# A change to a kernel

A Trainium2 kernel in raw Bass. Each change is traced through the code before it is run; then its result is given, and at the end why.

## The inputs

From the reference program:

~~~python
D_MODEL = 1024
BATCH = 1
SEQ = 512
DEPTH = 2
D_FF = 2816
EPS = 1e-6
FOURIER_GROUPS = 8
FOURIER_GROUP_DIM = 128
FOURIER_WIDTH = FOURIER_GROUPS * FOURIER_GROUP_DIM
DIL_PAIRS = ((128, 1), (512, 4), (2048, 16))
DIL_HEADS_PER_GROUP = 2
DIL_HEAD_DIM = 64
DIL_HEADS = DIL_HEADS_PER_GROUP * len(DIL_PAIRS)
DIL_WIDTH = DIL_HEADS * DIL_HEAD_DIM
DIL_OUT_WIDTH = DIL_HEADS_PER_GROUP * DIL_HEAD_DIM
DIFF_HEADS = 4
DIFF_HEAD_DIM = 64
DIFF_QK_WIDTH = DIFF_HEADS * 2 * DIFF_HEAD_DIM
DIFF_V_DIM = 2 * DIFF_HEAD_DIM
DIFF_V_WIDTH = DIFF_HEADS * DIFF_V_DIM
SUBLN_EPS = 1e-5
Q_BLOCK = 128
IN_WIDTH = FOURIER_WIDTH + 3 * DIL_WIDTH + 2 * DIFF_QK_WIDTH + DIFF_V_WIDTH
N_BRANCHES = 3
NUM_BUCKETS = 32
MAX_DISTANCE = 1024
N_BIAS_HEADS = DIL_HEADS + DIFF_HEADS
NEG_INF = -1e30
DEPTH_2 = 1
MEM_LEN = 256
ATTN_HEADS = 8
ATTN_KV_HEADS = 2
ATTN_HEAD_DIM = 64
ATTN_GROUP = ATTN_HEADS // ATTN_KV_HEADS
WINDOW = 128
ATTN_BLOCK = 128
ROPE_THETA = 10000.0
DN_HEADS = 4
def setup_inputs(seed=0):
    out = dict(first_inputs(seed))
    for name, value in second_inputs(seed + 1).items():
        if name != "x":
            out[name + "_2"] = value
    return out
def setup_inputs(seed=0):
    import zlib
    import numpy as np
    out = dict(_drawn_inputs(seed))
    spreads = {}
    factors = {'b_gate': 7.071,
     'g_dn_out_2': 4.432,
     'attn_sink_2': 8.0,
     'g_mix_post_2': 3.453,
     'g_cross_pre_2': 4.494,
     'g_mem_2': 2.917,
     'g_cross_post_2': 13.168,
     'g_ffn_pre_2': 11.047,
     'g_ffn_post_2': 22.847}
    for name, (base, spread) in spreads.items():
        noise = np.random.default_rng([zlib.crc32(name.encode()), seed]).standard_normal(out[name].shape)
        drawn = base * np.exp(spread * noise) if base else spread * noise
        out[name] = __import__('jax').numpy.asarray(drawn.astype(out[name].dtype))
    for name, factor in factors.items():
        out[name] = (out[name] * factor).astype(out[name].dtype)
    return out
~~~

## The kernel

This version passes the check below. Parts that the changes do not touch are left out, as marked.

~~~python
from contextlib import ExitStack, contextmanager
import numpy as np
import concourse.bass as bass
from concourse import mybir
F32 = mybir.dt.float32
F32R = mybir.dt.float32r
I32 = mybir.dt.int32
ALU = mybir.AluOpType
ACT = mybir.ActivationFunctionType
AX = mybir.AxisListType
ds = bass.ds
P = 128
S = 512
D = 1024
KT = D // P
LAYERS = 2
FF_PARTS = (6, 8, 8)
LANE_JOBS = 454
EPS = 1e-6
def tile(t, k, n=S):
    if isinstance(k, int):
        return t[:, k, 0:n]
    return t[:, ds(k, 1), 0:n].rearrange("p o n -> p (o n)")
class Count:
# ... lines 25 to 29 left out
    def now(self, key):
        value = self.n.get(key, self.first.get(key, 0))
        for reg, per in self.loops:
            if per.get(key, 0):
                value = reg * per[key] + value
        return value
    def up(self, key, by=1):
        self.n[key] = self.n.get(key, self.first.get(key, 0)) + by
        return by
    def next(self, key, by=1):
        self.up(key, by)
        return self.now(key)
    def take(self, key):
        value = self.now(key)
        self.up(key)
        return value
# ... lines 46 to 65 left out
DN_TILES = 12
# ... lines 67 to 157 left out
def ffn_jobs(gate, up, down):
    out, f0 = [], 0
    for n in FF_PARTS:
        cols = slice(f0 * P, (f0 + n) * P)
        pair = np.stack([weight_jobs(gate[:, cols]), weight_jobs(up[:, cols])], 1)
# ... lines 163 to 165 left out
def build(nc, jobs, x_in, small_in, mem_in, pos_in, rel_in, lam_in, dft_in, hot_in, eye_in,
          window_in, chunk_in, swap_in, rows8_in, out):
    NJ = jobs.shape[0]
    with ExitStack() as ctx:
        def sb(name, shape, dt=F32):
            return ctx.enter_context(nc.sbuf_tensor(name, shape, dt))
        def sem(name):
            return ctx.enter_context(nc.semaphore(name))
# ... lines 174 to 179 left out
        m_hi = sb("m_hi", [P, KT, S], F32R)
        m_lo = sb("m_lo", [P, KT, S], F32R)
        T = sb("T", [P, 8, S])
        gr, sg, ur, hf, xsq, acc, std = (T[:, i] for i in range(7))
        rs = sb("rs", [P, S])
        ones = sb("ones", [P, P])
        pt = sb("pt", [P, 30, S])
        tab = sb("tab", [P, BIAS_COLS])
        eye = sb("eye", [P, P])
        stats = sb("stats", [P, 416])
# ... lines 190 to 196 left out
        eps = sb("eps", [P, 3])
        banks = ctx.enter_context(nc.psum_tensor("ps", [P, 8, S], F32))
        ps = [banks[:, i] for i in range(8)]
        x_in_part = [sem(f"x_in_part{i}") for i in range(4)]
        raw_full = [[sem(f"raw_full{i}_half{half}") for half in range(2)] for i in range(2)]
        hi_done = [sem(f"hi_done{i}") for i in range(2)]
        job_half = [sem(f"job_half{i}") for i in range(2)]
        lo_done = [sem(f"lo_done{i}") for i in range(2)]
        job_done = [sem(f"job_done{i}") for i in range(2)]
        evac = [sem(f"evac{i}") for i in range(2)]
        names = """loaded setup_in mixer_in mem_loaded tile_squared par_ready vec_ready vec_stored tab_full
            silu_done h_done m_hi_done m_ready square_done acc_step u_hi_done u_ready stat_done std_done
            dve_step act_step out_done z_full z_act folded middle_full middle_copied pq_full q_copied y_done vt_full vt_done sc_full sc_free
            max_done exp_done prob_done tr_full tr_copied pv_full pv_copied ut_full ut_copied
            rows_full rows_copied mixw_exp mixw_done shares_stored shares_in oT_done total_done
# ... lines 212 to 218 stand in the diff
         max_done, exp_done, prob_done, tr_full, tr_copied, pv_full, pv_copied, ut_full, ut_copied,
         rows_full, rows_copied, mixw_exp, mixw_done, shares_stored, shares_in, oT_done, total_done,
# ... lines 221 to 227 stand in the diff
        FIRST |= {"lo0": 2, "lo1": 2, "rope_done": 2, "dn_copied": 2, "rows_copied": 2, "z_act": 2, "y_done": 2}
        JOB = {f"{k}{s}": 1 for k in ("job", "evac") for s in range(2)}
        PJOB = {**JOB, "lo0": 2, "lo1": 2}
        AJOB = {**JOB, "raw0": 16, "raw1": 16, "slot0": 1, "slot1": 1, "half0": 1, "half1": 1}
        flat = pt[:, :, :].rearrange("p a n -> p (a n)")
        ident = eye[:, 0:P]
        QB, KB, VB, QC, KC, VC = 8, 11, 14, 17, 21, 25
        OC_OF = (18, 19, 20, 16)
        MIX = 12
        MIX_PART = 14
# ... lines 238 to 264 left out
        AQ, AK, AV, DQ, DK, DV, AB, DG, AO = 0, 4, 5, 6, 10, 14, 18, 19, 24
# ... lines 266 to 271 left out
        ktok = tabt[:, 0:4]
        chunk = tabt[:, 4:8].rearrange("p a n -> p (a n)")
        rows8 = pt[0:8, 28:30].rearrange("p a n -> p (a n)")
# ... lines 275 to 278 left out
        gcol = stats[:, 96:128].rearrange("p (c r) -> p c r", c=4)
        bcol = stats[:, 128:160].rearrange("p (c r) -> p c r", c=4)
# ... lines 281 to 283 left out
        LANE = [[T[:, i] for i in range(7)], [pt[:, i] for i in range(6)] + [pt[:, 23]]]
        chunk_terms = (chunk_terms0, chunk_terms1)
        chunk_mm, chunk_dve, chunk_act = (chunk_mm0, chunk_mm1), (chunk_dve0, chunk_dve1), (chunk_act0, chunk_act1)
        turned, turn_copied = (turned0, turned1), (turn_copied0, turn_copied1)
        rows_in, decay_done = (rows_in0, rows_in1), (decay_done0, decay_done1)
        cross_full, own_full, own_done = (cross_full0, cross_full1), (own_full0, own_full1), (own_done0, own_done1)
# ... lines 290 to 295 stand in the diff
        g_rows = pt[0:8, AB]
        STAGES = 17
        TILE_OF = (AK, AQ, AQ + 1, AQ + 2, AQ + 3, AV, DQ, DQ + 1)
# ... lines 299 to 316 left out
        def four(t):
            return t.rearrange("p (h n) -> p h n", h=4)
# ... lines 319 to 323 left out
        def lane_bank(d, name):
            return ps[4 * d + ("level", "b2", "b0", "own").index(name)]
# ... lines 326 to 353 left out
        def _(pool):
# ... lines 355 to 365 left out
            def lane_decays(d, s):
# ... lines 367 to 373 left out
                pool.tensor_tensor(dk, g_row, g[:, :, None].broadcast_to([P, 4, P]), ALU.subtract).then_inc(pool_step, 1)
                pool.wait_ge(pool_step, 2 * s + d + 1)
                pool.tensor_tensor(dk, dk, incl_mask(d)[:, None, :].broadcast_to([P, 4, P]), ALU.add).then_inc(chunk_terms[d], 1)
            def lane_low(s):
                solved = 15 * s - (1 if s else 0)
                if s < 3:
                    for d in range(2):
                        lane_decays(d, s)
                    for d in range(2):
                        pool.wait_ge(decay_done[d], s + 2)
                        pool.tensor_tensor(beta_of[d], beta_of[d], LANE[d][5], ALU.mult).then_inc(weights_ready[d], 1)
                for d in range(2):
                    ch = s if d == 0 else 3 - s
                    cs = slice(ch * P, ch * P + P)
                    pool.wait_ge(chunk_mm[d], solved + 11)
                    pool.tensor_tensor(four(LANE[d][0]), pt[:, DV:DV + 4, cs],
                                       bcol[:, ch, 4 * d:4 * d + 4][:, :, None].broadcast_to([P, 4, P]), ALU.mult).then_inc(values_ready[d], 1)
                for d in range(2 if s < 3 else 0):
                    ch = s if d == 0 else 3 - s
                    cs = slice(ch * P, ch * P + P)
                    pool.wait_ge(chunk_mm[d], solved + 13)
# ... lines 395 to 400 stand in the diff
            if NJ % 2:
                for half in range(2):
# ... lines 403 to 405 left out
        def _(pe):
            c = Count(FIRST)
            for s in range(2):
                pe.sem_inc(job_done[s], 1)
                pe.sem_inc(job_half[s], 1)
            def job(s, hi, lo, ks=range(KT), ready=None, n=S, stat=False):
                pe.wait_ge(evac[s], c.take(f"evac{s}"))
# ... lines 413 to 546 left out
            def v_tiles(g):
                pe.wait_ge(vt_done, c.take("vt_done"))
                for r in range(4):
                    src = flat[:, (VB * S - 64 + r * P):(VB * S + 64 + r * P)] if g == 0 else tokens(r, pt[:, VB + g])
# ... lines 551 to 728 left out
            def window_attention():
# ... lines 730 to 748 left out
                for u in range(16):
# ... lines 750 to 754 left out
                    pe.wait_ge(tr_copied, c.take("tr_copied"))
# ... lines 756 to 762 left out
                    pe.wait_ge(pv_copied, c.take("pv_copied"))
                    for m in range(2):
                        for n, k in enumerate(keys):
                            mm = pe.matmul(ps[5][:, 64 * m:64 * m + 64], T[:, 4 + m, n * P:n * P + P], v[:, k, 64 * m:64 * m + 64],
                                           start=n == 0, stop=n == len(keys) - 1)
# ... lines 768 to 774 stand in the diff
                        pe.wait_ge(pv_copied, c.now("pv_copied"))
# ... lines 776 to 810 stand in the diff
                if h == 0:
                    pe.wait_ge(oT_done, c.now("oT_done") + 4)
                    c.up("oT_done", 4)
                pe.wait_ge(ut_copied, c.take("ut_copied"))
                for r in range(4):
                    mm = pe.transpose(ps[7][:, r * P:r * P + P], pt[:, AO + r, h * P:h * P + P], ident)
                mm.then_inc(ut_full, c.up("ut_full"))
            def new_part(d, m):
# ... lines 819 to 831 left out
                mm.then_inc(chunk_mm[d], c.up(f"mm{d}"))
# ... lines 833 to 843 left out
            def update(d, m):
                xtc, ac, b2 = LANE[d][2][:, 256:512], LANE[d][4][:, 0:256], lane_bank(d, "b2")
# ... lines 846 to 857 left out
                mm.then_inc(chunk_mm[d], c.up(f"mm{d}"))
            def lane_pe(d, step, stage):
                ch = step if d == 0 else 3 - step
                cs = slice(ch * P, ch * P + P)
                nt, sd, xx, xt, a1, dk, st = (four(t) for t in LANE[d])
                level, b0, own, b2 = (four(lane_bank(d, n)[:, :]) for n in ("level", "b0", "own", "b2"))
                def done(mm):
                    mm.then_inc(chunk_mm[d], c.up(f"mm{d}"))
# ... lines 866 to 871 left out
                def turn_next(d):
                    pe.wait_ge(next_ready[d], c.next(f"next{d}"))
                    for h in range(4):
                        mm = pe.transpose(four(lane_bank(d, "level")[:, :])[:, h], four(LANE[d][0])[:, h], ident)
                    mm.then_inc(next_full[d], c.up(f"turn_next{d}"))
                def queries_state(d):
                    at = (step if d == 0 else 3 - step) * P
                    for h in range(4):
# ... lines 880 to 892 stand in the diff
                        ready(2 if m == 1 and step else 1)
                        turn(d, m)
                        if d == 1:
                            for lane in range(2):
                                pe.wait_ge(turn_copied[lane], c.next(f"turn_copied{lane}"))
                                new_part(lane, m)
                    elif half == 0:
                        ready()
                        new_part(d, m)
                        if m == 3 and d == 1 and step:
# ... lines 903 to 908 stand in the diff
                            after = (ch + 1 if d == 0 else ch - 1) * P
                            keys_by(DK, slice(after, after + P))
                    else:
                        ready(2 if d == 0 and m == 2 and step else 1)
# ... lines 913 to 918 stand in the diff
                    for h in range(4):
                        mm = pe.matmul(b0[:, h], xt[:, h], nt[:, h], start=True, stop=True)
# ... lines 921 to 945 left out
            def value_job(k):
                s = k % 2
                for half in range(2):
                    pe.wait_ge(lo_done[s], c.next(f"lo{s}"))
                    w = half_of(half)
                    for t in range(2):
                        tok = slice(t * P, t * P + P)
                        bank = value_bank(t, half)
# ... lines 954 to 959 left out
            def cross():
                ready = (u_ready, c.now("u"))
                c.up("u", 8)
                def scores(h, q2):
                    if q2 == 0:
                        for s in range(2):
                            pe.wait_ge(evac[s], c.now(f"evac{s}"))
                    pe.wait_ge(sc_free, c.take("sc_free"))
                    for q in range(2):
                        qs = slice((2 * q2 + q) * P, (2 * q2 + q) * P + P)
                        for k in range(2):
                            mm = pe.matmul(ps[2][:, q * 256:q * 256 + 256], pt[:, 2 * h + k, qs], pt[:, 8 + 2 * h + k, 0:256],
                                           start=k == 0, stop=k == 1)
                    mm.then_inc(sc_full, c.up("sc_full"))
                scores(0, 0)
                pe.wait_ge(vm_done, 1)
                for h in range(4):
                    for q2 in range(2):
                        if q2:
                            scores(h, 1)
                        if h < 3:
                            job(q2, m_hi, m_lo)
                        else:
                            part_of_job(q2, u_hi, u_lo, range(6), ready)
                        pe.wait_ge(prob_done, c.next("prob"))
                        pe.wait_ge(tr_copied, c.take("tr_copied"))
                        for q in range(2):
                            for t in range(2):
                                mm = pe.transpose(ps[4][:, t * 256 + q * P:t * 256 + q * P + P], T[:, 0, q * 256 + t * P:q * 256 + t * P + P], ident)
                        mm.then_inc(tr_full, c.up("tr_full"))
                    if h < 3:
                        scores(h + 1, 0)
                    pe.wait_ge(tr_copied, c.now("tr_copied"))
                    pe.wait_ge(pv_copied, c.take("pv_copied"))
                    for f in range(2):
                        for t in range(2):
                            mm = pe.matmul(ps[5 + f][:, :], vm(2 * h + f, t), T[:, 2 + t], start=t == 0, stop=t == 1)
                    mm.then_inc(pv_full, c.up("pv_full"))
                for s in range(2):
                    part_of_job(s, u_hi, u_lo, range(6, KT), ready)
# ... lines 1000 to 1013 left out
        def _(act):
# ... lines 1015 to 1019 left out
            def split(s, half):
                if half == 0:
                    act.wait_ge(raw_full[s][0], c.next(f"raw{s}", 16))
                    act.wait_ge(job_half[s], c.take(f"half{s}"))
                else:
                    act.wait_ge(raw_full[s][1], c.now(f"raw{s}"))
                    act.wait_ge(job_done[s], c.take(f"slot{s}"))
                act.activation(w_hi[:, s, half_of(half)], raw[:, s, half_of(half)], ACT.Copy).then_inc(hi_done[s], 1)
            def pump(s):
                split(s, 0)
                split(s, 1)
# ... lines 1031 to 1049 left out
                act.activation(tile(m_hi, k), hf if src is None else src, ACT.Copy).then_inc(m_hi_done, c.up("m_hi"))
# ... lines 1051 to 1121 left out
                act.activation(tile(m_hi, g), T[:, 7 if g % 2 == 0 else 3], ACT.Copy).then_inc(m_hi_done, c.up("m_hi"))
# ... lines 1123 to 1151 left out
            def dense():
                def exps(u):
# ... lines 1154 to 1198 left out
                    act.activation(tile(m_hi, 1 + h), ps[7 - h % 2][:, :], ACT.Copy, scale=subln).then_inc(m_hi_done, c.up("m_hi"))
                    act.sem_inc(ut_copied, c.up("ut_copied"))
# ... lines 1201 to 1249 left out
            def step(ins):
                ins.then_inc(act_step, c.up("act"))
                act.wait_ge(act_step, c.now("act"))
# ... lines 1253 to 1359 left out
            def window_attention():
# ... lines 1361 to 1364 left out
                def exps(u):
# ... lines 1366 to 1373 left out
                def soft_rows():
                    act.wait_ge(row_terms, c.next("terms"))
# ... lines 1376 to 1378 left out
                    act.activation(e, e, ACT.Ln, bias=ones[0:8, 0:1]).then_inc(row_exps, c.up("exps"))
                exps(0)
                exps(1)
                for u in range(16):
# ... lines 1383 to 1385 left out
                    act.activation(T[:, 5, 0:n], ps[6][:, 0:n], ACT.Copy).then_inc(tr_copied, c.up("tr_copied"))
# ... lines 1387 to 1390 left out
                    if 0 < u <= DN_TILES:
                        act.wait_ge(conv_done, c.next("conv_done"))
                        act.activation(pt[:, DQ + u - 1], T[:, 6 + (u - 1) % 2], ACT.Silu).then_inc(conv_silu, c.up("conv"))
                    if u == 13:
                        soft_rows()
                    if u == 14:
                        act.activation(beta_rows, pt[32:40, AB], ACT.Sigmoid).then_inc(row_exps, c.up("exps"))
                        act.wait_ge(row_exps, c.now("exps"))
                        act.dma_start(rows_dram[8:16], beta_rows).then_inc(rows_stored, 16)
# ... lines 1400 to 1435 stand in the diff
                        if stage < 12:
                            ins = act.activation(LANE[d][2][:, 256:512], turn_bank(d, stage // 2), ACT.Copy)
                        else:
                            for rows in CORNERS:
                                ins = act.activation(four(LANE[d][3])[rows, :, rows], four(lane_bank(d, "b0")[:, :])[rows, :, rows], ACT.Copy)
                        ins.then_inc(turn_copied[d], c.up(f"turn_copied{d}"))
                        if stage == 2 and s < 3 and (s or d):
                            if s == 0:
                                act.wait_ge(rows_stored, 32)
                            for lane in range(2):
                                act.wait_ge(next_ready[lane], s + 1)
# ... lines 1447 to 1450 left out
                    elif stage == SOLVE:
                        act.wait_ge(chunk_mm[d], c.next(f"mm{d}", 13))
# ... lines 1453 to 1458 left out
                    if (s == 0 and stage == 0) or (s < 3 and stage == 10):
                        ends = decay_ends[d][(s + (stage > 0)) % 2]
                        act.wait_ge(chunk_terms[d], c.next(f"terms{d}"))
# ... lines 1462 to 1497 left out
            def cross():
                def values_out(h):
                    act.wait_ge(pv_full, c.next("pv_full"))
                    for f in range(2):
                        act.activation(tile(u_hi, 2 * h + f), ps[5 + f][:, :], ACT.Copy).then_inc(u_hi_done, c.up("u_hi"))
                for h in range(4):
                    pump(1)
                    for q2 in range(2):
                        act.wait_ge(max_done, c.next("max"))
                        for q in range(2):
                            ins = act.activation(T[:, 0, q * 256:q * 256 + 256], ps[2][:, q * 256:q * 256 + 256], ACT.Exp, scale=0.0625,
                                                 bias=stats[:, 48 + q:49 + q], accum_out=stats[:, 52 + q:53 + q])
                        ins.then_inc(exp_done, c.up("exp"))
                        if q2 == 0:
                            if h:
                                values_out(h - 1)
                            if h < 3:
                                pump(0)
                                skip(0)
                                skip(1)
                        act.wait_ge(tr_full, c.next("tr_full"))
                        act.activation(T[:, 2:4, q2 * 256:q2 * 256 + 256], ps[4][:, :].rearrange("p (t n) -> p t n", t=2), ACT.Copy).then_inc(tr_copied, c.up("tr_copied"))
                values_out(3)
# ... lines 1521 to 1552 left out
        def _(dve):
# ... lines 1554 to 1567 left out
            def step(ins):
                ins.then_inc(dve_step, c.up("dve"))
                dve.wait_ge(dve_step, c.now("dve"))
# ... lines 1571 to 1713 left out
            def mix_step(i):
                g = (i + 1) // 2
                dst = pt[:, MIX_PART + (g > 0)]
# ... lines 1717 to 1731 left out
                    dve.sem_inc(logits_ready, c.up("logits_ready"))
# ... lines 1733 to 1870 left out
            def second():
# ... lines 1872 to 1908 left out
                for part, n in enumerate(FF_PARTS):
# ... lines 1910 to 1918 left out
                    if part:
                        with c.loop(dve, 4, JOB if part == 1 else {**JOB, "square": 2, "acc": 2}) as i:
                            for s in range(2):
                                dve.wait_ge(job_done[s], c.next(f"job{s}"))
                                dst = tile(pt, i * 2 + s)
# ... lines 1924 to 1951 left out
            def window_attention():
# ... lines 1953 to 1990 left out
                    dve.tensor_scalar(z, z, 0.0, None, ALU.max).then_inc(row_terms, c.up("terms"))
                def sums_of(chunks):
                    for ch in chunks:
                        cs = slice(ch * P, ch * P + P)
# ... lines 1995 to 1998 left out
                def first_rows():
                    dve.wait_ge(row_exps, c.next("exps"))
                    dve.wait_ge(row_terms, c.now("terms"))
# ... lines 2002 to 2004 left out
                def last_rows():
# ... lines 2006 to 2008 left out
                    dve.scalar_tensor_tensor(out=g_rows, in0=back, scalar=small[0:8, FORWARD + 1:FORWARD + 2], in1=ahead,
                                             op0=ALU.mult, op1=ALU.add).then_inc(rows_step, c.up("rows_step"))
                logits(0)
                logits(1)
                for u in range(16):
# ... lines 2014 to 2019 left out
                    if u < DN_TILES:
                        convolution(u)
                    elif u < 15:
# ... lines 2023 to 2032 stand in the diff
                    dve.wait_ge(conv_silu, i - 1)
                tap = lambda t: small[:, CONV + 5 * i + t:CONV + 5 * i + t + 1]
                step(dve.tensor_scalar(dst, src, tap(2), None, ALU.mult))
                for t in (0, 1, 3, 4):
                    to, frm = (slice(2 - t, S), slice(0, S - 2 + t)) if t < 2 else (slice(0, S + 2 - t), slice(t - 2, S))
                    ins = dve.scalar_tensor_tensor(out=dst[:, to], in0=src[:, frm], scalar=tap(t), in1=dst[:, to], op0=ALU.mult, op1=ALU.add)
                    if t < 4:
# ... lines 2040 to 2067 stand in the diff
                dve.wait_ge(tab3_in, 16)
                def output_squares(r):
                    step(dve.tensor_tensor(T[:, 7], pt[:, AO + r], pt[:, AO + r], ALU.mult))
                    step(dve.tensor_reduce(stats[:, 4 * r:4 * r + 4], four(T[:, 7]), AX.X, ALU.add))
                for d, chunk_step, stage in lane_stages():
# ... lines 2073 to 2075 left out
                    if (d, chunk_step) == (1, 3) and stage in (6, 8):
                        for lane in range(2):
                            dve.wait_ge(chunk_dve[lane], c.now(f"cd{lane}"))
                        output_squares(2 if stage == 6 else 1)
                for d in range(2):
# ... lines 2081 to 2091 stand in the diff
                    if r:
                        key_out(r)
                for h in range(4):
                    dve.wait_ge(ut_full, UT_BEFORE + h + 1)
# ... lines 2096 to 2098 left out
                    dve.sem_inc(ut_copied, 1)
# ... lines 2100 to 2128 left out
            def key_out(j):
                dve.wait_ge(job_done[j % 2], c.next(f"job{j % 2}"))
                dve.tensor_copy(pt[:, 8 + j, 0:256], ps[j % 2][:, 0:256]).then_inc(evac[j % 2], c.up(f"evac{j % 2}"))
            def memory_out(j):
                dve.wait_ge(job_done[j % 2], c.next(f"job{j % 2}"))
                dve.tensor_tensor(pt[:, 8 + j, 0:256], ps[j % 2][:, 0:256], rs_mem[:, :], ALU.mult).then_inc(evac[j % 2], c.up(f"evac{j % 2}"))
            def lane_dve(d, s, stage):
                ch = s if d == 0 else 3 - s
                cs = slice(ch * P, ch * P + P)
                nt, sd, xx, xt, a1, dk, st = (four(t) for t in LANE[d])
                level, b0, own, b2 = (four(lane_bank(d, n)[:, :]) for n in ("level", "b0", "own", "b2"))
                per_head = lambda v: v[:, :, None].broadcast_to([P, 4, P])
                def products():
                    dve.wait_ge(chunk_mm[d], c.next(f"mm{d}"))
                def ready(ins):
                    ins.then_inc(chunk_dve[d], c.up(f"cd{d}"))
                first, second = CORNERS[d], CORNERS[1 - d]
# ... lines 2146 to 2155 stand in the diff
                elif stage < SOLVE:
                    m, half = divmod(stage, 2)
                    products()
                    if half == 0:
                        if m < 6:
                            ready(dve.tensor_tensor(LANE[d][4][:, 0:256].rearrange("p (b t n) -> p b t n", b=2, t=2), corner(new_at),
# ... lines 2162 to 2173 left out
                        ready(dve.tensor_scalar(xt[first, :, second], lane_bank(d, "b2")[first, 0:256].rearrange("p (h n) -> p h n", h=4),
                                                -1.0, None, ALU.mult))
# ... lines 2176 to 2200 left out
            def decays(d, s, g_row):
                g, dk = gcol[:, s if d == 0 else 3 - s, 4 * d:4 * d + 4], four(LANE[d][5])
                ends, last = decay_ends[d][s % 2], P - 1 if d == 0 else 0
                dve.wait_ge(chunk_dve[d], c.now(f"cd{d}"))
                dve.tensor_tensor(ends[:, 0:4], g_row[:, :, last], g, ALU.subtract)
                dve.tensor_copy(ends[:, 4:8], g_row[:, :, last])
                for h in range(4):
                    ins = dve.scalar_tensor_tensor(out=dk[:, h], in0=g_row[:, h], scalar=g[:, h:h + 1], in1=incl_mask(d),
                                                   op0=ALU.subtract, op1=ALU.add)
                ins.then_inc(chunk_terms[d], c.up(f"terms{d}"))
# ... lines 2211 to 2234 left out
            def outputs(d, s):
                ch = s if d == 0 else 3 - s
                o, b0, b1 = four(pt[:, AO + ch]), four(lane_bank(d, "b0")[:, :]), four(lane_bank(d, "own")[:, :])
# ... lines 2238 to 2248 left out
            def cross():
                def values_low(h):
                    for f in range(2):
                        dve.wait_ge(u_hi_done, c.next("u_hi"))
                        dve.tensor_tensor(tile(u_lo, 2 * h + f), ps[5 + f][:, :], tile(u_hi, 2 * h + f).bitcast(F32),
                                          ALU.subtract).then_inc(u_ready, c.up("u"))
                    dve.wait_ge(u_ready, c.now("u"))
                    dve.sem_inc(pv_copied, c.up("pv_copied"))
                for h in range(4):
                    for q2 in range(2):
                        dve.wait_ge(sc_full, c.next("sc_full"))
                        top, share = stats[:, 48:50], stats[:, 56:58]
                        step(dve.tensor_reduce(top, ps[2][:, :].rearrange("p (q n) -> p q n", q=2), AX.X, ALU.max, negate=True))
                        dve.tensor_scalar(top, top, 0.0625, None, ALU.mult).then_inc(max_done, c.up("max"))
                        dve.wait_ge(exp_done, c.next("exp"))
                        dve.sem_inc(sc_free, c.up("sc_free"))
                        step(dve.reciprocal(share, stats[:, 52:54]))
                        p = T[:, 0].rearrange("p (q n) -> p q n", q=2)
                        dve.tensor_tensor(p, p, share[:, :, None].broadcast_to([P, 2, 256]), ALU.mult).then_inc(prob_done, c.up("prob"))
                        if q2 == 0 and h:
                            values_low(h - 1)
                        if h < 3:
                            scaled(q2, pt[:, 2 * h + 2 + q2])
                values_low(3)
# ... lines 2273 to 2296 left out
def arrays_of(i):
# ... lines 2298 to 2309 left out
    heads = w[:, :512].reshape(D, 2, 4, 64).transpose(0, 2, 1, 3).reshape(D, 512)
# ... lines 2311 to 2361 left out
~~~

## The check

Each version is built for the chip and then run in the instruction-level simulator with its race detector on. The run must end, and the outputs must be finite and agree with the reference within bounds. A version can fail by a data race, a semaphore race, a deadlock, NaN or inf, wrong values, a read of memory that it has not written, or a refusal by the build. The simulator fills memory that was never written with NaN and refuses most reads of bytes that still belong to an earlier tile.

## Change 1, to the kernel above

~~~diff
--- before.py
+++ after.py
@@ -212,7 +212,7 @@
             x_done tab2_in rope_full rope_done conv_done conv_silu rows_step kq_ready bc_full chunk_mm0 chunk_mm1
             gain_squared gain_rooted angles_ready tables_ready tab3_in row_terms row_exps chunk_terms0 chunk_terms1
             chunk_dve0 chunk_dve1 chunk_act0 chunk_act1 turned0 turned1 turn_copied0 turn_copied1 rows_stored rows_in0 rows_in1
-            decay_done0 decay_done1 cross_full0 cross_full1 own_full0 own_full1 own_done0 own_done1 next_ready0 next_ready1 next_full0 next_full1 query_state0 query_state1 weights_ready0 weights_ready1 values_ready0 values_ready1 keys_ready0 keys_ready1 pool_step dn_full dn_copied vm_done diag_done rs_full inner_loops logits_ready"""
+            decay_done0 decay_done1 cross_full0 cross_full1 own_full0 own_full1 own_done0 own_done1 next_ready0 next_ready1 next_full0 next_full1 query_state0 query_state1 weights_ready0 weights_ready1 values_ready0 values_ready1 keys_ready0 keys_ready1 queries_squared norms_full corners_clear pool_step dn_full dn_copied vm_done diag_done rs_full inner_loops logits_ready"""
         (loaded, setup_in, mixer_in, mem_loaded, tile_squared, par_ready, vec_ready, vec_stored, tab_full,
          silu_done, h_done, m_hi_done, m_ready, square_done, acc_step, u_hi_done, u_ready, stat_done, std_done,
          dve_step, act_step, out_done, z_full, z_act, folded, middle_full, middle_copied, pq_full, q_copied, y_done, vt_full, vt_done, sc_full, sc_free,
@@ -221,7 +221,7 @@
          x_done, tab2_in, rope_full, rope_done, conv_done, conv_silu, rows_step, kq_ready, bc_full, chunk_mm0, chunk_mm1,
          gain_squared, gain_rooted, angles_ready, tables_ready, tab3_in, row_terms, row_exps, chunk_terms0, chunk_terms1,
          chunk_dve0, chunk_dve1, chunk_act0, chunk_act1, turned0, turned1, turn_copied0, turn_copied1, rows_stored, rows_in0, rows_in1,
-         decay_done0, decay_done1, cross_full0, cross_full1, own_full0, own_full1, own_done0, own_done1, next_ready0, next_ready1, next_full0, next_full1, query_state0, query_state1, weights_ready0, weights_ready1, values_ready0, values_ready1, keys_ready0, keys_ready1, pool_step, dn_full, dn_copied, vm_done, diag_done, rs_full, inner_loops, logits_ready) = [sem(n) for n in names.split()]
+         decay_done0, decay_done1, cross_full0, cross_full1, own_full0, own_full1, own_done0, own_done1, next_ready0, next_ready1, next_full0, next_full1, query_state0, query_state1, weights_ready0, weights_ready1, values_ready0, values_ready1, keys_ready0, keys_ready1, queries_squared, norms_full, corners_clear, pool_step, dn_full, dn_copied, vm_done, diag_done, rs_full, inner_loops, logits_ready) = [sem(n) for n in names.split()]
         FIRST = {k + str(i): 1 for k in ("job", "slot", "half", "evac") for i in range(2)}
         FIRST |= {k: 1 for k in ("q_copied", "vt_done", "sc_free", "tr_copied", "pv_copied",
                                  "ut_copied", "oT_done")}
@@ -290,6 +290,8 @@
         next_ready, next_full = (next_ready0, next_ready1), (next_full0, next_full1)
         query_state = (query_state0, query_state1)
         weights_ready, values_ready, keys_ready = (weights_ready0, weights_ready1), (values_ready0, values_ready1), (keys_ready0, keys_ready1)
+        key_sums, key_scales = stats[:, 16:32], stats[:, 48:64]
+        query_scales, query_squares = stats[:, 32:48], stats[:, 64:80]
         g_of, beta_of = [pt[:, 28], pt[:, 29]], [pt[:, AB], T[:, 7]]
         mem_squares = rs[:, :]
         beta_rows = T[0:8, 7]
@@ -395,6 +397,9 @@
                     pool.tensor_tensor(four(LANE[d][4]), ktok[:, :, cs],
                                        decay_ends[d][s % 2][:, 0:4][:, :, None].broadcast_to([P, 4, P]), ALU.mult).then_inc(keys_ready[d], 1)
             jobs_low(0, LANE_JOBS // 2)
+            for d in range(2):
+                pool.wait_ge(chunk_mm[d], 1)
+                pool.memset(LANE[d][3], 0.0).then_inc(corners_clear, 1)
             for s in range(4):
                 lane_low(s)
             jobs_low(LANE_JOBS // 2, NJ // 2)
@@ -768,7 +773,7 @@
                     mm.then_inc(pv_full, c.up("pv_full"))
                 free = c.now("ut_copied")
                 c.up("ut_copied", 4)
-                for f in range(4):
+                def outputs_turned(f):
                     if f != 1:
                         pe.wait_ge(ut_copied, free + max(f - 1, 0))
                     if f == 0:
@@ -776,35 +781,47 @@
                     for r in range(4):
                         mm = pe.transpose(ps[7 - f % 2][:, r * P:r * P + P], pt[:, AO + r, f * P:f * P + P], ident)
                     mm.then_inc(ut_full, c.up("ut_full"))
+                pe.wait_ge(conv_silu, DN_TILES)
+                for pair in range(2):
+                    for i in range(2 * pair, 2 * pair + 2):
+                        turn_tile(2 + i % 2, pt[:, DK + i])
+                    for f in range(2 * pair, 2 * pair + 2):
+                        outputs_turned(f)
+            def turn_tile(bank, src):
+                pe.wait_ge(dn_copied, c.take("dn_copied") - 1)
+                for r in range(4):
+                    mm = pe.transpose(ps[bank][:, r * P:r * P + P], src[:, r * P:r * P + P], ident)
+                mm.then_inc(dn_full, c.up("dn_full"))
             def delta_net():
-                pe.wait_ge(rows_step, c.next("rows_step", 1))
+                pe.wait_ge(rows_step, 1)
                 pe.wait_ge(row_exps, 2)
                 for r in range(4):
-                    pe.transpose(ps[5][:, r * 8:r * 8 + 8], g_rows[:, r * P:r * P + P], ident[0:8, 0:8])
+                    pe.transpose(ps[4][:, r * 8:r * 8 + 8], g_rows[:, r * P:r * P + P], ident[0:8, 0:8])
                 for r in range(4):
-                    mm = pe.transpose(ps[4][:, r * 8:r * 8 + 8], beta_rows[:, r * P:r * P + P], ident[0:8, 0:8])
+                    mm = pe.transpose(ps[4][:, 32 + r * 8:40 + r * 8], beta_rows[:, r * P:r * P + P], ident[0:8, 0:8])
                 mm.then_inc(bc_full, 1)
-                for i in range(8):
-                    pe.wait_ge(conv_silu, c.next("conv"))
-                    pe.wait_ge(dn_copied, c.take("dn_copied") - 1)
+                for h in range(4):
+                    pe.wait_ge(queries_squared, h + 1)
                     for r in range(4):
-                        mm = pe.transpose(ps[2 + i % 2][:, r * P:r * P + P], pt[:, DQ + i, r * P:r * P + P], ident)
-                    mm.then_inc(dn_full, c.up("dn_full"))
+                        mm = pe.matmul(ps[4][:, 64 + 4 * r + h:65 + 4 * r + h], T[:, h, r * P:r * P + P], ones[:, 0:1], start=True, stop=True)
+                mm.then_inc(norms_full, 1)
+                def cross(d, heads):
+                    cs = slice(0, P) if d == 0 else slice(3 * P, 4 * P)
+                    for h in heads:
+                        row = rows8[:, (4 * d + h) * P:(4 * d + h) * P + P]
+                        pe.matmul(four(lane_bank(d, "b0")[:, :])[:, h], row, g_rows[:, cs], start=True, stop=True)
+                        mm = pe.matmul(four(lane_bank(d, "b2")[:, :])[:, h], row, beta_rows[:, cs], start=True, stop=True)
+                    if heads[-1] == 3:
+                        mm.then_inc(cross_full[d], c.up(f"cross{d}"))
+                pe.wait_ge(evac[1], c.now("evac1"))
+                pe.wait_ge(dn_copied, c.now("dn_copied"))
+                cross(0, range(4))
+                pe.wait_ge(ut_copied, c.now("ut_copied"))
                 for i in range(4):
-                    pe.wait_ge(conv_silu, c.next("conv"))
-                    pe.wait_ge(dn_copied, c.take("dn_copied") - 1)
-                    for r in range(4):
-                        mm = pe.transpose(ps[2 + i % 2][:, r * P:r * P + P], pt[:, DV + i, r * P:r * P + P], ident)
-                    mm.then_inc(dn_full, c.up("dn_full"))
-                for i in range(8):
                     pe.wait_ge(kq_ready, c.next("kq"))
-                    pe.wait_ge(dn_copied, c.take("dn_copied") - 1)
-                    src = T[:, i] if i < 4 else ktok[:, i - 4]
-                    for r in range(4):
-                        mm = pe.transpose(ps[2 + i % 2][:, r * P:r * P + P], src[:, r * P:r * P + P], ident)
-                    mm.then_inc(dn_full, c.up("dn_full"))
+                    turn_tile((7, 3)[i % 2], ktok[:, i])
+                    cross(1, (i,))
                 pe.wait_ge(dn_copied, c.now("dn_copied"))
-                pe.wait_ge(rows_step, c.next("rows_step", 1))
                 for d, step, stage in lane_stages():
                     lane_pe(d, step, stage)
             def head_out(h):
@@ -880,13 +897,12 @@
                         mm = pe.matmul(four(lane_bank(d, "own")[:, :])[:, h], pt[:, DQ + h, at:at + P], four(LANE[d][6])[:, h], start=True, stop=True)
                     mm.then_inc(query_state[d], c.up(f"qs{d}"))
                 if stage == 0 and step == 0:
-                    for h in range(4):
-                        pe.matmul(b0[:, h], rows8[:, (4 * d + h) * P:(4 * d + h) * P + P], g_rows[:, cs], start=True, stop=True)
-                        mm = pe.matmul(b2[:, h], rows8[:, (4 * d + h) * P:(4 * d + h) * P + P], beta_rows[:, cs], start=True, stop=True)
-                    mm.then_inc(cross_full[d], c.up(f"cross{d}"))
                     keys_by(DK, cs)
                 elif stage == 1 and step == 0:
                     turn_next(d)
+                    if d == 1:
+                        for i in range(2):
+                            turn_tile((3, 7)[i], pt[:, DV + i])
                 elif 1 < stage < SOLVE:
                     m, half = divmod(stage, 2)
                     if half == 0 and m < 3:
@@ -903,6 +919,8 @@
                             ready()
                         turn(d, m)
                         if m == 3:
+                            if step == 0 and d == 0:
+                                pe.wait_ge(dn_copied, c.now("dn_copied"))
                             keys_by(DQ, cs)
                         elif m == 5 and step < 3:
                             pe.wait_ge(own_done[d], c.next(f"owned{d}"))
@@ -913,6 +931,9 @@
                         if m >= 3:
                             pe.wait_ge(turn_copied[d], c.next(f"turn_copied{d}"))
                         update(d, m)
+                        if (d, step, m) == (1, 0, 1):
+                            for i in range(2, 4):
+                                turn_tile((3, 7)[i % 2], pt[:, DV + i])
                 elif stage == SOLVE:
                     ready()
                     pe.wait_ge(values_ready[d], step + 1)
@@ -1400,36 +1421,45 @@
                     if u < 14:
                         exps(u + 2)
                 c.up("pv_full", 16)
-                for f in range(4):
-                    act.wait_ge(ut_full, c.next("ut_full"))
-                    if f == 0:
-                        act.dma_start(chunk, chunk_in).then_inc(tab3_in, 16)
-                    act.activation(tile(m_hi, f), ps[7 - f % 2][:, :], ACT.Copy).then_inc(m_hi_done, c.up("m_hi"))
+                act.wait_ge(rows_step, 1)
+                for pair in range(2):
+                    for i in range(2 * pair, 2 * pair + 2):
+                        turned_tile(2 + i % 2, ktok[:, i])
+                    for f in range(2 * pair, 2 * pair + 2):
+                        act.wait_ge(ut_full, c.next("ut_full"))
+                        if f == 0:
+                            act.dma_start(chunk, chunk_in).then_inc(tab3_in, 16)
+                        act.activation(tile(m_hi, f), ps[7 - f % 2][:, :], ACT.Copy).then_inc(m_hi_done, c.up("m_hi"))
                 c.up("m", 4)
+            def turned_tile(bank, dst):
+                act.wait_ge(dn_full, c.next("dn_full"))
+                act.activation(dst, ps[bank][:, :], ACT.Copy).then_inc(dn_copied, c.up("dn_copied"))
             def delta_net():
-                def to_tokens(i, dst):
-                    act.wait_ge(dn_full, c.next("dn_full"))
-                    act.activation(dst, ps[2 + i % 2][:, :], ACT.Copy).then_inc(dn_copied, c.up("dn_copied"))
-                act.wait_ge(rows_step, 1)
+                for h in range(4):
+                    act.activation(T[:, h], pt[:, DQ + h], ACT.Square).then_inc(queries_squared, 1)
                 act.dma_start(rows_dram[0:8], g_rows).then_inc(rows_stored, 16)
-                for i in range(DN_TILES):
-                    to_tokens(i, T[:, i] if i < 4 else ktok[:, i - 4] if i < 8 else pt[:, DV + i - 8])
-                for half in range(2):
-                    sums = stats[:, 16 * half:16 * half + 16]
-                    act.wait_ge(row_terms, c.next("terms"))
-                    act.activation(sums, sums, ACT.Sqrt, bias=eps[:, 0:1]).then_inc(row_exps, c.up("exps"))
+                act.wait_ge(row_terms, c.next("terms"))
+                act.activation(key_sums, key_sums, ACT.Sqrt, bias=eps[:, 0:1]).then_inc(row_exps, c.up("exps"))
+                act.wait_ge(norms_full, 1)
+                act.activation(query_scales, ps[4][:, 64:80], ACT.Sqrt, bias=eps[:, 0:1]).then_inc(row_exps, c.up("exps"))
                 act.wait_ge(row_terms, c.next("terms"))
                 act.activation(eg, gcol, ACT.Exp).then_inc(row_exps, c.up("exps"))
-                for i in range(8):
-                    to_tokens(i, pt[:, DQ + i])
-                pump(1)
-                assert c.now("raw0") == c.now("raw1") == 8 * LANE_JOBS
+                for i in range(4):
+                    turned_tile((7, 3)[i % 2], pt[:, DK + i])
                 def load_rows(d, s):
                     after = (s if d == 0 else 3 - s) * P
                     for first, to in ((0, g_of[d]), (8, beta_of[d])):
                         act.dma_start(four(to), bass.AP(rows_dram.tensor, (first + 4 * d) * S + after, [[0, P], [S, 4], [1, P]])).then_inc(rows_in[d], 16)
                 for d, s, stage in lane_stages():
                     input_act(d, s, stage)
+                    if (d, s) == (1, 0) and stage in (1, 3):
+                        for i in range(stage - 1, stage + 1):
+                            turned_tile((3, 7)[i % 2], pt[:, DV + i])
+                    elif (d, s, stage) == (1, 0, 5):
+                        pump(1)
+                        assert c.now("raw0") == c.now("raw1") == 8 * LANE_JOBS
+                    elif (d, s, stage) == (0, 0, 12):
+                        act.wait_ge(corners_clear, 2)
                     memory_act(d, s, stage, (0, 2, 3))
                     if stage < SOLVE and stage > 1 and stage % 2 == 0:
                         act.wait_ge(turned[d], c.next(f"turned{d}"))
@@ -2023,10 +2053,25 @@
                         (row_logits, first_rows, last_rows)[u - DN_TILES]()
                     outputs(u)
                 scaled(1, pt[:, 23])
-                for f in range(4):
+                def lower_turned(f):
                     lower(f, ps[7 - f % 2][:, :])
                     dve.wait_ge(m_ready, c.now("m"))
                     dve.sem_inc(ut_copied, 1)
+                def key_squares(i):
+                    dve.wait_ge(dn_copied, c.next("dn_copied"))
+                    step(dve.tensor_tensor(T[:, 6], ktok[:, i], ktok[:, i], ALU.mult))
+                    step(dve.tensor_reduce(key_sums[:, 4 * i:4 * i + 4], four(T[:, 6]), AX.X, ALU.add))
+                key_squares(0)
+                lower_turned(0)
+                lower_turned(1)
+                for i in range(1, 4):
+                    key_squares(i)
+                dve.sem_inc(row_terms, c.up("terms"))
+                dve.wait_ge(bc_full, 1)
+                dve.tensor_copy(gcol.rearrange("p c r -> p (c r)"), ps[4][:, 0:32]).then_inc(row_terms, c.up("terms"))
+                step(dve.tensor_copy(bcol.rearrange("p c r -> p (c r)"), ps[4][:, 32:64]))
+                lower_turned(2)
+                lower_turned(3)
             def convolution(i):
                 src, dst = pt[:, DQ + i], T[:, 6 + i % 2]
                 if i >= 2:
@@ -2040,28 +2085,16 @@
                         step(ins)
                 ins.then_inc(conv_done, c.up("conv_done"))
             def delta_net():
-                for i in range(8):
-                    dve.wait_ge(dn_copied, c.next("dn_copied"))
-                    t = T[:, i] if i < 4 else ktok[:, i - 4]
-                    sq = T[:, 6]
-                    if i == 0:
-                        dve.wait_ge(conv_silu, 11)
-                    step(dve.tensor_tensor(sq, t, t, ALU.mult))
-                    step(dve.tensor_reduce(stats[:, 4 * i:4 * i + 4], four(sq), AX.X, ALU.add))
-                    if i % 4 == 3:
-                        dve.sem_inc(row_terms, c.up("terms"))
-                c.up("dn_copied", 12)
-                dve.wait_ge(bc_full, 1)
-                dve.tensor_copy(gcol.rearrange("p c r -> p (c r)"), ps[5][:, 0:32]).then_inc(row_terms, c.up("terms"))
-                step(dve.tensor_copy(bcol.rearrange("p c r -> p (c r)"), ps[4][:, 0:32]))
-                for i in range(8):
-                    if i % 4 == 0:
-                        dve.wait_ge(row_exps, c.next("exps"))
-                        step(dve.reciprocal(stats[:, 32 + 4 * i:48 + 4 * i], stats[:, 4 * i:4 * i + 16]))
-                    if i == 0:
-                        step(dve.tensor_scalar(stats[:, 32:48], stats[:, 32:48], float(P ** -0.5), None, ALU.mult))
-                    t = four(T[:, i] if i < 4 else ktok[:, i - 4])
-                    dve.tensor_tensor(t, t, stats[:, 32 + 4 * i:36 + 4 * i, None].broadcast_to([P, 4, P]), ALU.mult).then_inc(kq_ready, c.up("kq"))
+                c.up("dn_copied", 8)
+                dve.wait_ge(row_exps, c.next("exps"))
+                step(dve.reciprocal(key_scales, key_sums))
+                for i in range(4):
+                    t = four(ktok[:, i])
+                    dve.tensor_tensor(t, t, key_scales[:, 4 * i:4 * i + 4, None].broadcast_to([P, 4, P]), ALU.mult).then_inc(kq_ready, c.up("kq"))
+                dve.wait_ge(row_exps, c.next("exps"))
+                step(dve.reciprocal(query_scales, query_scales))
+                step(dve.tensor_scalar(query_scales, query_scales, float(P ** -0.5), None, ALU.mult))
+                step(dve.tensor_tensor(query_squares, query_scales, query_scales, ALU.mult))
                 dve.wait_ge(row_exps, c.next("exps"))
                 dve.tensor_tensor(beg, eg, bcol, ALU.mult).then_inc(rows_step, c.up("rows_step"))
                 dve.wait_ge(rows_step, c.now("rows_step"))
@@ -2081,11 +2114,12 @@
                     dve.wait_ge(chunk_dve[d], c.now(f"cd{d}"))
                 output_squares(0)
                 output_squares(3)
-                dve.sem_inc(row_terms, c.up("terms"))
+                dve.tensor_tensor(stats[:, 0:16], stats[:, 0:16], query_squares, ALU.mult).then_inc(row_terms, c.up("terms"))
                 key_out(0)
                 dve.wait_ge(std_done, c.next("std", 2))
                 dve.wait_ge(row_exps, c.next("exps"))
                 step(dve.reciprocal(stats[:, 16:32], stats[:, 0:16]))
+                step(dve.tensor_tensor(stats[:, 16:32], stats[:, 16:32], query_scales, ALU.mult))
                 for r in range(4):
                     o = four(pt[:, AO + r])
                     dve.tensor_tensor(o, o, stats[:, 16 + 4 * r:20 + 4 * r, None].broadcast_to([P, 4, P]), ALU.mult).then_inc(oT_done, c.up("oT_done"))
@@ -2146,10 +2180,11 @@
                 corner = lambda at: solve_banks[d][:, :, at:at + P].rearrange("p b (t n) -> p b t n", t=2)
                 if stage == 0:
                     if s == 0:
-                        dve.wait_ge(cross_full[d], c.next(f"cross{d}"))
-                        decays(d, 0, b0)
+                        if d == 0:
+                            for lane in range(2):
+                                dve.wait_ge(cross_full[lane], c.next(f"cross{lane}"))
+                                decays(lane, 0, four(lane_bank(lane, "b0")[:, :]))
                         next_matrix(d, b2)
-                        step(dve.memset(LANE[d][3], 0.0))
                 elif stage == 1:
                     if s == 0:
                         first_level(d)
~~~

### Trace

1. Inventory, in diff order.
- Names: semaphores `queries_squared`, `norms_full` and `corners_clear` are added.
- Views: `key_sums` is stats 16:32, `key_scales` 48:64, `query_scales` 32:48, `query_squares` 64:80.
- Pool: two memsets of `LANE[d][3]` after `chunk_mm[d] >= 1`.
- PE window tail: key tiles are transposed into ps[2]/ps[3] between the four output turns in ps[7]/ps[6].
- PE `delta_net`: g and beta rows both go to ps[4] (columns 0:32 and 32:64), query norms to ps[4] 64:80, `cross` to b0/b2, scaled keys through ps[7]/ps[3].
- PE lanes: the cross block moves out of stage 0, and the value turns move to lane 1 stages 1 and 3, in ps[3]/ps[7].
- ACT: key copies move into the window tail; Squares into T[:, 0:4], square roots, four key copies back, value copies in the lanes, `pump(1)` later, a wait on `corners_clear`.
- DVE: `key_squares`, the gcol/bcol copies inside the window tail, key scaling only, query scales applied at the output, both first `decays` at lane 0, memset removed.

2. Do the two name lists agree? Both gain the same three names between `keys_ready1` and `pool_step`. This closes.

3. Does the `dn_copied` arithmetic hold? The PE count starts at 2, and `take - 1` gives 1, 2, 3, 4 for DK tiles 0 to 3. DVE's first `next` gives 3, so the base value is 2, and tile 2 (ps[2]) waits for copy 0 and tile 3 (ps[3]) for copy 1. The scaled tiles wait 5, 6, 7, 8: tile 5 in ps[3] wants copy 3, value 6, which it has. Before the lanes the PE waits 10. Value tiles wait 9, 10, 11, 12; tile 8 in ps[3] follows tile 7 there, covered by that wait for 10. Tile 10 in ps[3] wants copy 8, value 11. Every bank reuse is covered.

4. Can the window tail deadlock? PE order is DK0, DK1, out 0, out 1, DK2, DK3, out 2, out 3. ACT copies in exactly that order. DVE runs squares 0, lower 0, lower 1, squares 1 to 3, then `dve.wait_ge(bc_full, 1)`, then lower 2 and 3. PE output turn 3 waits `free + 2`, supplied by lower 1. `bc_full` therefore needs nothing from lower 2. ACT's one direct wait on DVE in the tail, `act.wait_ge(rows_step, 1)`, is met by `last_rows`, ahead of DVE's tail; ACT then reaches `queries_squared` after its `ut_full` waits. No cycle appears.

5. Is T[:, 6] free for `key_squares`? ACT's last Silu reading from it precedes its first key copy in ACT order, and DVE waits for that copy. Closed.

6. Bank ps[4]. PE writes both row groups, then `mm.then_inc(bc_full, 1)`. Next it runs `pe.wait_ge(queries_squared, h + 1)` and matmuls to `ps[4][:, 64 + 4 * r + h:...]`. DVE, after `bc_full`, reads `ps[4][:, 0:32]` and `ps[4][:, 32:64]`. All 128 columns concerned lie in one 2 KiB bank: bytes 0 to 255 for DVE, 256 to 319 for the norms, on all four quadrants. Does anything order the DVE reads with the norm matmuls?

7. The increment that admits the matmuls is ACT's: `act.activation(T[:, h], pt[:, DQ + h], ACT.Square).then_inc(queries_squared, 1)`. Ahead of it on ACT is the `ut_full` wait for turn 3. That turn waits on lower 1, which precedes the DVE copies in DVE order. So for h = 0 the matmul depends on DVE only through lower 1. The DVE copies depend on PE only through `bc_full`, which precedes the norms. No wait joins the two in either direction; DVE's `row_terms` increment from the gcol copy is awaited by ACT only after `norms_full`.

8. Can they meet in time? After lower 1, DVE has three squares and three reductions over 512 elements to run, while ACT has one copy and four Squares. Each group is a few microseconds, so the copies and the last norm matmuls lie near each other. The Trainium skill's PSUM page states that a TensorE write and a VectorE read of one bank and quadrant collide even at disjoint columns, and that guarding must be by bank. Disjoint columns therefore do not close this.

9. The same bank has a second pair. ACT reads `ps[4][:, 64:80]` after `norms_full`, whereas the bcol copy on DVE has no order with that Sqrt. Two readers on different engines also collide by that page. The old code put the g rows in ps[5] and the beta rows in ps[4] and had no norm matmul in either.

10. `row_terms` values: the DVE `sem_inc` follows a completed `step`, then the gcol copy increments. Both come from one engine in order, and ACT waits the first for key roots and the second for Exp. ACT's row_exps order is key roots, query roots, Exp, and DVE consumes them in that order. The bcol copy completes through `step` before use.

11. `cross(0)` writes ps[2] and ps[1]: guarded by `dn_copied` and evac1. `cross(1)` writes ps[6] and ps[5], after all `ut_copied`. DVE reads b0 and b2 only after `cross_full`, which is raised at the last head. `decays(1, ...)` at lane 0 waits the second `cross_full`, which PE raises before the lanes start. Closed.

12. Memset of T[:, 3]: Pool waits `chunk_mm[0] >= 1`, raised after the norm matmuls in PE order, so the squares have been read. The ACT corner write waits `corners_clear` 2 before stage 12. The DVE corner write's stage is partly left out, but it comes after the block products; nothing printed contradicts it.

13. Values: the pool reads pt[:, DV...] after `chunk_mm` reaches 11, later than the PE wait on `dn_copied` at lane 0 m == 3, which follows the value turns. Queries stay unscaled, sums are multiplied by `query_squares`, and the inverse root is multiplied by `query_scales`: algebraically the same normalised output.

14. Weighing: counts, cycles and values close. What remains is ps[4], where TensorE norm writes and DVE row copies share bank and quadrants with no semaphore between them, with the ACT read against the bcol copy beside it. That is an ordering gap on every schedule as printed, though actual overlap depends on timing. The forecast is a PSUM bank conflict, reported as a data race.

Verdict before the run: it fails with a data race (chance of passing: 24 in 100).

### Result

The version failed with a data race.

~~~text
PsumBankConflict: PSUM bank conflict (core 0): DVE READ(ps) and the earlier PE WRITE(ps) both use PSUM bank 4, partitions 0-31, and nothing orders them: the earlier instruction is PE instruction #11507 and engine DVE is only synchronized with PE instructions through #11491.
Prior Instruction I-4923 :  PE Matmult out=[dt.float32@ps_set+2127:[[4096, 128], [1, 1]]] in=[dt.float32@ones_set:[[128, 128], [1, 1]], dt.float32@T_set+1920:[[4096, 128], [1, 128]]] start_tensor_calc=True stop_tensor_calc=True tile_size=(128, 128) tile_position=(0, 0)  update:S[norms_full]++1
Current Instruction I-13725 : DVE TensorCopy wait:S[bc_full]>=1 out=[dt.float32@stats_set+96:[[416, 128], [1, 32]]] in=[dt.float32@ps_set+2048:[[4096, 128], [1, 32]]]  update:S[row_terms]++1
~~~

## Trying a fix

Steps 6 to 9 found it: I-4923, PE #11507, writes bank 4 column 79; I-13725, the gcol copy, knows PE only through #11491, 16 matmuls earlier. The repair must order both DVE copies before every norm; lower 2's `ut_copied` increment follows both and also covers ACT's root.

~~~diff
--- before.py
+++ after.py
@@ -801,4 +801,5 @@
                     mm = pe.transpose(ps[4][:, 32 + r * 8:40 + r * 8], beta_rows[:, r * P:r * P + P], ident[0:8, 0:8])
                 mm.then_inc(bc_full, 1)
+                pe.wait_ge(ut_copied, c.now("ut_copied") - 1)
                 for h in range(4):
                     pe.wait_ge(queries_squared, h + 1)
~~~

`c.now("ut_copied") - 1` is `free + 3`, raised by lower 2 after the completed bcol step. Lower 2 needs only turn 2, its ACT copy and `bc_full`, all obtainable before the new wait, so no cycle is visible. ACT's root follows `norms_full` and inherits the order. The remaining risk is a fault hidden behind this one, such as the Pool memset against the corner writes, or the value turns inside the lanes. Chance of passing: 69 in 100.

The patched version passed the check.

The run confirms that PE's wait orders bank 4 for the checker; the patched version was not run on a chip. It cures the fault but adds more order than needed: the norms also wait for lower 2, which works on ps[7] and touches nothing in bank 4. In the text before this run, "Lower 2 needs only turn 2" is false: DVE order also puts key squares 1 to 3, with their `dn_copied` waits, before it. Those copies are obtainable. The "must" there is too strict as well: norms written to a bank that no other engine is then using would also remove this pair.

## Why change 1 failed

The rule that decides the case is in the Trainium skill's PSUM page: two engines must be ordered per bank and quadrant, and disjoint columns do not help. Before the change, the g rows went to ps[5] and the beta rows to ps[4], and PE wrote no norms beside them. The query sums came from DVE's own `tensor_reduce` into `stats`, so DVE's row copies met no later norm write.

On a chip, overlap would raise `PSUM_COLLISION` and could corrupt the copied rows, by that page. Whether the two overlap in time there is not run.

The trace in hindsight. The forecast was right, by the real cause. Steps 6 and 7 decided it. Step 6 has one false count: "All 128 columns concerned" should be 80, namely 0:64 read by DVE and 64:80 written by PE; its byte ranges are right. Step 12 leaned partly on a partly left-out DVE corner stage, and step 8 guessed at durations. The result settles the doubt over timing for the checker: no overlap need be shown. Step 9's second pair, ACT's root against the bcol copy, is real in the printed code but not named by the message; the patched version orders it, since ACT's root follows `norms_full`, and the norms now follow the bcol copy.

To carry over. When a change adds an access to a PSUM bank, even to free columns, check that every other engine's access to that bank and quadrant is ordered with it in one direction, directly or through other waits. When a wait is added to put the new access last, check that the increment it waits for comes after the last of the other accesses, and that the engine which raises it does not first wait for the new result.
